# A change to a kernel

A Trainium2 kernel in Tile. Each change is traced through the code before it is run; then its result is given, and at the end why.

## The inputs

From the reference program:

~~~python
D_MODEL = 1024
BATCH = 1
SEQ = 1024
DEPTH = 1
CTX_LEN = 256
GRID_W = 64
N_MIXERS = 3
ALPHA = (2 * DEPTH) ** 0.25
BETA = (8 * DEPTH) ** -0.25
LN_EPS = 1e-6
RMS_EPS = 1e-6
N_MOD = 6
FFN_HIDDEN = -(-8 * D_MODEL // (3 * 256)) * 256
POOL_WINDOWS = (2, 4, 8, 16)
N_POOL_GROUPS = len(POOL_WINDOWS)
POOL_GROUP_DIM = D_MODEL // N_POOL_GROUPS
HGRN_HEAD_DIM = 128
HGRN_HEADS = D_MODEL // HGRN_HEAD_DIM
HGRN_CHUNK = 64
NA_HEAD_DIM = 64
NA_HEADS = D_MODEL // NA_HEAD_DIM
NA_ROWS = 8
NA_COLS = 16
NA_QBLOCK = 16
NA_KBAND = 32
N_POOL_LAYERS = len(range(0, DEPTH, N_MIXERS))
N_HGRN_LAYERS = len(range(1, DEPTH, N_MIXERS))
N_NA_LAYERS = len(range(2, DEPTH, N_MIXERS))
DEPTH_2 = 2
EPS = 1e-6
DA_HEADS = 8
DA_QK_DIM = 64
DA_V_DIM = 2 * DA_QK_DIM
DA_WIDTH = DA_HEADS * DA_V_DIM
Q_BLOCK = 128
ML_HEADS = 4
ML_QK_DIM = 128
ML_V_DIM = 256
ML_WIDTH = ML_HEADS * ML_V_DIM
ML_CHUNK = 128
CONV_WIDTH = 4
SG_GROUPS = 8
SG_CHUNK = 128
SG_WIDTH = 2 * D_MODEL
def setup_inputs(seed=0):
    out = dict(first_inputs(seed))
    for name, value in second_inputs(seed + 1).items():
        if name != "x":
            out[name + "_2"] = value
    return out
def setup_inputs(seed=0):
    import zlib
    import numpy as np
    out = dict(_drawn_inputs(seed))
    spreads = {}
    factors = {'pool_scale': 8.0,
     'l0_b_igate_2': 64.0,
     'l0_conv_b_2': 4.337,
     'l0_lambda_k2_2': 7.049,
     'l1_sg_norm_g_2': 3.525}
    for name, (base, spread) in spreads.items():
        noise = np.random.default_rng([zlib.crc32(name.encode()), seed]).standard_normal(out[name].shape)
        drawn = base * np.exp(spread * noise) if base else spread * noise
        out[name] = __import__('jax').numpy.asarray(drawn.astype(out[name].dtype))
    for name, factor in factors.items():
        out[name] = (out[name] * factor).astype(out[name].dtype)
    return out
~~~

## The kernel

This version passes the check below. Parts that the changes do not touch are left out, as marked.

~~~python
import math
from contextlib import ExitStack
import numpy as np
import concourse.bacc as bacc
import concourse.bass as bass
import concourse.tile as tile
from concourse import mybir
from concourse.bass_utils import run_bass_kernel_spmd
F32 = mybir.dt.float32
F32R = mybir.dt.float32r
BF16 = mybir.dt.bfloat16
AF = mybir.ActivationFunctionType
# ... lines 13 to 16 left out
P = 128
S = 1024
D = 1024
KD = D // P
NT = S // P
F = 2816
NF = F // P
ALPHA = 2.0 ** 0.25
EPS = 1e-6
WINDOWS = (2, 4, 8, 16)
PAD = 8
LAM_INIT = 0.8 - 0.6 * math.exp(-0.3 * 0)
# ... lines 29 to 41 stand in the diff
        cnt = np.clip(t + hi + 1, 0, S) - np.clip(t - lo, 0, S)
        a[:, C_FAC + g * NT:C_FAC + (g + 1) * NT] = (w / cnt).reshape(NT, P).T
# ... lines 44 to 53 stand in the diff
    dbg = dbg or {}
    const = es.enter_context(tc.tile_pool(name="const", bufs=1))
    dram = es.enter_context(tc.tile_pool(name="dram", bufs=1, space=DRAM))
    htp = es.enter_context(tc.tile_pool(name="htp", bufs=1))
    wp = es.enter_context(tc.tile_pool(name="wp", bufs=2))
    ps = es.enter_context(tc.tile_pool(name="ps", bufs=2, space=PSUM))
    def dtile(name, shape):
        if name in dbg:
            return dbg[name]
        return dram.tile(shape, F32, name=name, tag=name)
    x2_d = dtile("x2_d", [S, D])
    h1_d = dtile("h1_d", [S, D])
    y0_d = dtile("y0_d", [2048, S])
# ... lines 67 to 83 stand in the diff
        def __init__(self, name):
            self.hi = [htp.tile([P, KD, 512], F32R, name=f"{name}_hi{h}", tag=f"hi{h}") for h in range(2)]
            self.lo = [htp.tile([P, KD, 512], F32R, name=f"{name}_lo{h}", tag=f"lo{h}") for h in range(2)]
    def load_w(srcs, scale=None):
        hi = wp.tile([P, KD, 256], F32R, name="whi", tag="whi")
        lo = wp.tile([P, KD, 256], F32R, name="wlo", tag="wlo")
        for kk in range(2):
            raw = wp.tile([P, 4, 256], F32, name="wraw", tag="wraw", bufs=3)
            c0 = 0
            for s in srcs:
                c = s.shape[1]
                nc.sync.dma_start(
                    out=raw[:, :, c0:c0 + c],
                    in_=s[kk * 512:(kk + 1) * 512, :].rearrange("(k p) c -> p k c", p=P))
                c0 += c
            ksl = slice(kk * 4, kk * 4 + 4)
            nc.scalar.activation(out=hi[:, ksl, :], in_=raw, func=AF.Copy)
            nc.vector.tensor_tensor(out=lo[:, ksl, :], in0=raw, in1=hi[:, ksl, :].bitcast(F32), op=ALU.subtract)
        return hi, lo
    def load_wo(src, j, scale=None, row=None):
        hi = wp.tile([P, 2, D], F32R, name="wohi", tag="whi")
        lo = wp.tile([P, 2, D], F32R, name="wolo", tag="wlo")
        for b in range(2):
            raw = wp.tile([P, D], F32, name="wraw", tag="wraw", bufs=3)
            nc.sync.dma_start(out=raw, in_=src[(2 * j + b) * P:(2 * j + b + 1) * P, :])
            if row is not None:
                nc.gpsimd.tensor_tensor(out=raw, in0=raw, in1=row, op=ALU.mult)
            if scale is None:
                nc.scalar.activation(out=hi[:, b, :], in_=raw, func=AF.Copy)
                nc.vector.tensor_tensor(out=lo[:, b, :], in0=raw, in1=hi[:, b, :].bitcast(F32), op=ALU.subtract)
            else:
                sc = scale(2 * j + b)
                nc.scalar.activation(out=hi[:, b, :], in_=raw, func=AF.Identity, scale=sc)
                nc.vector.scalar_tensor_tensor(out=lo[:, b, :], in0=raw, scalar=sc, in1=hi[:, b, :].bitcast(F32),
                                               op0=ALU.mult, op1=ALU.subtract)
        return hi, lo
    def t_unit(o, w, c0, ht, half, c=P):
        whi, wlo = w
# ... lines 122 to 126 left out
    def n_unit(o, w, ht, t):
        whi, wlo = w
        h, ts = t // 4, slice((t % 4) * P, (t % 4 + 1) * P)
# ... lines 130 to 136 left out
            o = ps.tile([P, 2, 256], F32, name="mm", tag="mm")
# ... lines 138 to 140 left out
    def split_into(ht, t, src, tmp, pool_lo):
        h, ts = t // 4, slice((t % 4) * P, (t % 4 + 1) * P)
        for d in range(2):
            tp = ps.tile([P, 4, P], F32, name="tp", tag="x")
            for k in range(4):
                nc.tensor.transpose(tp[:, k, :], src[:, (4 * d + k) * P:(4 * d + k + 1) * P], ident)
            ksl = slice(4 * d, 4 * d + 4)
            hi, lo = ht.hi[h][:, ksl, ts], ht.lo[h][:, ksl, ts]
            if d in pool_lo:
                f = tmp[:, d * 512:(d + 1) * 512].rearrange("p (k t) -> p k t", k=4)
                nc.scalar.activation(out=f, in_=tp, func=AF.Copy)
                nc.scalar.activation(out=hi, in_=f, func=AF.Copy)
                nc.gpsimd.tensor_tensor(out=lo, in0=f, in1=hi.bitcast(F32), op=ALU.subtract)
            else:
                nc.scalar.activation(out=hi, in_=tp, func=AF.Copy)
# ... lines 156 to 171 stand in the diff
    put_rows(R_CB, v1(A["l0_conv_b_2"]))
# ... lines 173 to 199 stand in the diff
            nmod[0] += 1
            for kk in range(2):
                nc.sync.dma_start(out=m[:, 4 * kk:4 * kk + 4, :],
                                  in_=mw[kk * 512:(kk + 1) * 512, ch * D + j * 512:ch * D + (j + 1) * 512]
                                  .rearrange("(k p) c -> p k c", p=P))
            return m
        def mod_cols(ch, bias, name):
            o = ps.tile([P, KD], F32, name="mc", tag="mm")
            for j in range(2):
                m = mod_piece(ch, j)
                for b in range(4):
                    for k in range(KD):
                        nc.tensor.matmul(o[:, 4 * j + b:4 * j + b + 1], lhsT=m[:, k, b * P:(b + 1) * P],
                                         rhs=s_c[:, k:k + 1], start=(k == 0), stop=(k == KD - 1))
# ... lines 214 to 243 stand in the diff
                step *= 2
                cur = win
            ws = cur[:, PAD - lo:PAD - lo + S]
            ed = st.tile([P, 16], F32, name="ed", bufs=2)
            cc = C_CNT + g * 16
            nc.vector.tensor_tensor(out=ed[:, :8], in0=xT[:, PAD:PAD + 8], in1=cst[:, cc:cc + 8], op=ALU.mult)
            nc.vector.tensor_tensor(out=ed[:, 8:], in0=xT[:, PAD + S - 8:PAD + S], in1=cst[:, cc + 8:cc + 16],
                                    op=ALU.mult)
            body = xT[:, PAD:PAD + S]
            nc.vector.scalar_tensor_tensor(out=body, in0=body, scalar=-float(w), in1=ws, op0=ALU.mult, op1=ALU.add)
            nc.vector.tensor_tensor(out=body[:, :8], in0=ed[:, :8], in1=ws[:, :8], op=ALU.add)
            nc.vector.tensor_tensor(out=body[:, S - 8:], in0=ed[:, 8:], in1=ws[:, S - 8:], op=ALU.add)
        pw = wp.tile([P, KD, 256], F32, name="pw", tag="wlo")
        nc.sync.dma_start(out=pw, in_=A["pool_w"][0].rearrange("g (k p) d -> p (g k) d", p=P))
        for g, w in enumerate(WINDOWS):
            nc.vector.tensor_scalar(out=r4[:, 0, g * 256:(g + 1) * 256], in0=r4[:, 0, g * 256:(g + 1) * 256],
                                    scalar1=1.0 / w, scalar2=None, op0=ALU.mult)
        for b in range(KD):
# ... lines 262 to 288 stand in the diff
                nc.vector.bn_stats(out=bs[:, i, :], in_=x[:, i * 512:(i + 1) * 512])
# ... lines 290 to 305 stand in the diff
                    gs = slice(g * 256, (g + 1) * 256)
                    yf = st.tile([P, 256], F32, name="yf", bufs=2)
                    nc.scalar.activation(out=yf, in_=y[:, gs], func=AF.Identity,
                                         scale=cst[:, C_FAC + g * NT + t:C_FAC + g * NT + t + 1])
                    nc.vector.scalar_tensor_tensor(out=a[:, gs], in0=a[:, gs], scalar=ALPHA, in1=yf,
                                                   op0=ALU.mult, op1=ALU.add)
            else:
                nc.vector.scalar_tensor_tensor(out=a, in0=a, scalar=ALPHA, in1=y, op0=ALU.mult, op1=ALU.add)
            mv = const.tile([P, 2], F32, name="mv", bufs=2)
# ... lines 315 to 320 stand in the diff
                for k in range(4):
                    nc.tensor.transpose(tp[:, k, :], a[:, (4 * d + k) * P:(4 * d + k + 1) * P], ident)
# ... lines 323 to 351 stand in the diff
                    t_unit(og, wg, b * P, ht, half)
                    sg = ff.tile([P, 512], F32, name="sg", bufs=2)
                    nc.scalar.activation(out=sg, in_=og, func=AF.Silu)
                    ou = ps.tile([P, 512], F32, name="mm", tag="mm")
                    t_unit(ou, wu, b * P, ht, half)
                    nc.vector.tensor_tensor(out=sg, in0=sg, in1=ou, op=ALU.mult)
                    nc.scalar.activation(out=ph[:, hs], in_=sg, func=AF.Copy)
# ... lines 359 to 384 stand in the diff
                        nc.tensor.matmul(o[:, ds_], lhsT=ph[:, ts], rhs=wlo[:, b, ds_], start=False, stop=False)
                    for d in range(2):
                        ds_ = slice(d * 512, (d + 1) * 512)
# ... lines 388 to 394 stand in the diff
                nmr = const.tile([P, 1], F32, name="nmr", bufs=2)
                nc.vector.scalar_tensor_tensor(out=nmr, in0=mv[:, 0:1], scalar=-1.0, in1=mv[:, 1:2],
                                               op0=ALU.mult, op1=ALU.mult)
# ... lines 398 to 408 stand in the diff
                A["l0_post_g_2"], x2_d, A["l1_pre_g_2"], h1_d, (hh := HT("ho")))
    ht = hh
    odd_mixer(tc, locals())
    out_product(tc, locals(), "o1", y1_d, A["l1_w_out_2"], None, A["l1_post_g_2"], h1_d, None, out, None)
    es.close()
def pre_norm(nc, const, junk, rsqrt, hn, split_into, ht, t, a, grow, tmp, pool_lo):
    ss = const.tile([P, 1], F32, name="ss", bufs=2)
    nc.scalar.activation(out=junk, in_=a, func=AF.Square, accum_out=ss)
    nc.vector.tensor_scalar(out=ss, in0=ss, scalar1=1.0 / D, scalar2=EPS, op0=ALU.mult, op1=ALU.add)
    rsqrt(ss, ss)
    nc.vector.scalar_tensor_tensor(out=hn, in0=a, scalar=ss, in1=grow, op0=ALU.mult, op1=ALU.mult)
    split_into(ht, t, hn, tmp, pool_lo)
def even_mixer(tc, L):
    nc = tc.nc
    A, ht, ps, const, dram, cols, ident, identb, maskb, upper = (
        L[n] for n in ("A", "ht", "ps", "const", "dram", "cols", "ident", "identb", "maskb", "upper"))
    load_w, t_unit, n_product, rsqrt, bcast, junk, wp = (
        L[n] for n in ("load_w", "t_unit", "n_product", "rsqrt", "bcast", "junk", "wp"))
# ... lines 427 to 439 stand in the diff
        nc.sync.dma_start(out=gb[0:4, :], in_=A["l0_b_igate_2"].rearrange("(h o) -> h o", o=1))
        nc.sync.dma_start(out=gb[4:8, :], in_=A["l0_b_fgate_2"].rearrange("(h o) -> h o", o=1))
        gtmp = ev.tile([P, 2048], F32, name="gtmp", tag="og")
        gts = gtmp[0:8, 0:S]
        for half in range(2):
            o = ps.tile([P, 512], F32, name="mm", tag="mm")
            t_unit(o[0:8, :], (gwh, gwl), 0, ht, half, c=8)
            nc.vector.tensor_scalar(out=gts[:, half * 512:(half + 1) * 512], in0=o[0:8, :], scalar1=gb,
                                    scalar2=None, op0=ALU.add)
        nc.gpsimd.dma_start(out=gt_d, in_=gts)
        R = 32
# ... lines 451 to 460 left out
        tp = ps.tile([P, R], F32, name="tp", tag="x")
# ... lines 462 to 504 left out
        mc = const.tile([R, 2], F32, name="mc2")
# ... lines 506 to 516 left out
        tp = ps.tile([P, 3, R], F32, name="tp", tag="x")
# ... lines 518 to 538 left out
            o = ps.tile([P, 512], F32, name="mm", tag="mm")
# ... lines 540 to 559 left out
        for pair in range(4):
            vn = ev.tile([P, NT, 257], F32, name="vn", tag="vn")
            zs = ev.tile([P, NT, 256], F32, name="zs", tag="zs")
            for hh in range(2):
# ... lines 564 to 572 left out
                if hh == 0:
                    wz = load_w([w_in[:, E_Z + pair * 256:E_Z + (pair + 1) * 256]])
                    def ev_z(pr, o):
                        th = ev.tile([P, 2, 256], F32, name="th", tag="th", bufs=2)
# ... lines 577 to 581 left out
                yn = ev.tile([P, NT, P], F32, name="yn", tag="yn", bufs=1)
                for ib in range(2):
                    ob = ps.tile([P, 4, P], F32, name="ob", tag="x")
                    for ii in range(4):
# ... lines 586 to 612 left out
                        for j0 in range(0, i + 1, 4):
                            j1 = min(j0 + 4, i + 1)
                            tp = ps.tile([P, 4, P], F32, name="tp", tag="x")
# ... lines 616 to 623 left out
                    for ii in range(4):
                        nc.scalar.activation(out=junk[:, 0:P], in_=ob[:, ii, :], func=AF.Square, accum_out=ss[:, ii:ii + 1])
                    nc.vector.reciprocal(out=ri, in_=s0[:, 0, 4 * ib:4 * ib + 4])
                    nc.vector.tensor_tensor(out=ss, in0=ss, in1=ri, op=ALU.mult)
                    nc.vector.tensor_tensor(out=ss, in0=ss, in1=ri, op=ALU.mult)
                    nc.vector.tensor_scalar(out=ss, in0=ss, scalar1=1.0 / P, scalar2=EPS, op0=ALU.mult, op1=ALU.add)
                    rsqrt(fa, ss)
                    nc.vector.tensor_tensor(out=fa, in0=fa, in1=ri, op=ALU.mult)
                    for ii in range(4):
                        t = 4 * ib + ii
                        nc.vector.scalar_tensor_tensor(out=yn[:, t, :], in0=ob[:, ii, :], scalar=fa[:, ii:ii + 1],
                                                       in1=zs[:, t, hh * P:(hh + 1) * P], op0=ALU.mult, op1=ALU.mult)
                    tp = ps.tile([P, 4, P], F32, name="tp", tag="x")
                    for ii in range(4):
# ... lines 638 to 644 stand in the diff
            for i in range(2):
                blk = i * 4 + h
                xp = ev.tile([P, S + 4], F32, name="xp", tag=f"f{i}")
                nc.vector.memset(xp[:, 0:3], 0.0)
                for half in range(2):
                    o = ps.tile([P, 512], F32, name="mm", tag="mm")
                    t_unit(o, wqk, i * P, ht, half)
                    nc.scalar.activation(out=xp[:, 3 + half * 512:3 + (half + 1) * 512], in_=o, func=AF.Copy)
                cv = ev.tile([P, S], F32, name="cv", tag=f"f{2 + i}")
                cw = lambda j: cols[:, R_CW + j * 8 + blk:R_CW + j * 8 + blk + 1]
                nc.vector.tensor_scalar(out=cv, in0=xp[:, 0:S], scalar1=cw(0), scalar2=cols[:, R_CB + blk:R_CB + blk + 1],
                                        op0=ALU.mult, op1=ALU.add)
                for j in range(1, 4):
                    nc.vector.scalar_tensor_tensor(out=cv, in0=xp[:, j:j + S], scalar=cw(j), in1=cv,
                                                   op0=ALU.mult, op1=ALU.add)
                th = ev.tile([P, S], F32, name="cth", tag=f"pe{i}", bufs=2)
# ... lines 661 to 674 left out
            nc.gpsimd.affine_select(out=dm, in_=dm, pattern=[[0, NT], [1, P]], base=0, channel_multiplier=-1,
                                    compare_op=ALU.is_ge, fill=0.0)
# ... lines 677 to 684 left out
            wo = load_w([w_in[:, E_MO + h * 256:E_MO + (h + 1) * 256]])
# ... lines 686 to 690 left out
            def ev_z(pr, o):
                th = ev.tile([P, 2, 256], F32, name="th", tag="th", bufs=2)
# ... lines 693 to 706 left out
            for c in range(NT):
# ... lines 708 to 713 left out
                if c < NT - 1:
                    tp = ps.tile([P, P], F32, name="tp", tag="x")
# ... lines 716 to 735 left out
            nc.vector.tensor_scalar(out=ss, in0=ss, scalar1=0.25 / 256, scalar2=EPS, op0=ALU.mult, op1=ALU.add)
            rsqrt(fa, ss)
            nc.vector.scalar_tensor_tensor(out=fa, in0=fa, scalar=0.5, in1=rc, op0=ALU.mult, op1=ALU.mult)
            for c in range(NT):
                nc.vector.scalar_tensor_tensor(out=og[:, c, :], in0=og[:, c, :], scalar=fa[:, c:c + 1],
                                               in1=zs[:, c, :], op0=ALU.mult, op1=ALU.mult)
            for e in range(2):
                for g4 in range(2):
                    tp = ps.tile([P, 4, P], F32, name="tp", tag="x")
                    for i in range(4):
                        nc.tensor.transpose(tp[:, i, :], og[:, 4 * g4 + i, e * P:(e + 1) * P], ident)
# ... lines 747 to 753 stand in the diff
    load_w, t_unit, n_product, rsqrt, bcast, junk, wp = (
        L[n] for n in ("load_w", "t_unit", "n_product", "rsqrt", "bcast", "junk", "wp"))
    y1_d = L["y1_d"]
    w_in = A["l1_w_in_2"]
    with tc.tile_pool(name="od", bufs=1, reuse_waits="tile") as od:
        vn = [od.tile([P, NT, 256], F32, name=f"v{b}", tag=f"v{b}") for b in range(8)]
        sv = const.tile([P, NT, 8], F32, name="sv")
        for b in range(8):
            w = load_w([w_in[:, 2048 + b * 256:2048 + (b + 1) * 256]])
            def ev_v(pr, o):
                dst = vn[b][:, 2 * pr:2 * pr + 2, :]
                nc.scalar.activation(out=dst, in_=o, func=AF.Gelu_apprx_tanh)
# ... lines 766 to 771 left out
        for g4 in range(2):
            tp = ps.tile([P, 4, P], F32, name="tp", tag="x")
# ... lines 774 to 787 left out
        for e2 in range(8):
            wu = load_w([w_in[:, e2 * 256:(e2 + 1) * 256]])
            wz = load_w([w_in[:, 4096 + e2 * 256:4096 + (e2 + 1) * 256]])
            for b in range(2):
                e = 2 * e2 + b
                for half in range(2):
                    o = ps.tile([P, 512], F32, name="mm", tag="mm")
# ... lines 795 to 797 left out
                    o = ps.tile([P, 512], F32, name="mm", tag="mm")
                    t_unit(o, wz, b * P, ht, half)
                    th = od.tile([P, 512], F32, name="th", bufs=2)
                    nc.scalar.activation(out=th, in_=o, func=AF.Tanh, scale=0.5)
                    nc.vector.scalar_tensor_tensor(out=th, in0=th, scalar=1.0, in1=o, op0=ALU.add, op1=ALU.mult)
                    nc.vector.scalar_tensor_tensor(out=u, in0=u, scalar=0.5, in1=th, op0=ALU.mult, op1=ALU.mult)
                    o = ps.tile([P, 4, P], F32, name="vs", tag="x")
                    for i in range(4):
                        nc.tensor.matmul(o[:, i, :], lhsT=vn[e2][:, 4 * half + i, b * P:(b + 1) * P], rhs=ws[:, e2, :],
                                         start=True, stop=True)
                    y = od.tile([P, 512], F32, name="y", bufs=2)
                    nc.vector.scalar_tensor_tensor(out=y.rearrange("p (c t) -> p c t", c=4), in0=o,
                                                   scalar=cols[:, R_SG + e:R_SG + e + 1],
# ... lines 811 to 832 stand in the diff
                raw = op.tile([P, S], F32, name="yr", tag="yr", bufs=2)
                r0 = (2 * j + b) * P
                nc.sync.dma_start(out=raw, in_=y_d[r0:r0 + P, :])
                yh = op.tile([P, S], F32R, name="yh", tag="yh", bufs=4)
                yl = op.tile([P, S], F32R, name="yl", tag="yl", bufs=4)
# ... lines 838 to 849 stand in the diff
                        nc.tensor.matmul(o[:, ds_], lhsT=yh[:, ts], rhs=wlo[:, b, ds_], start=False, stop=False)
                    for d in range(2):
# ... lines 852 to 862 stand in the diff
                ss = const.tile([P, 1], F32, name="ss", bufs=2)
                nc.scalar.activation(out=junk, in_=a, func=AF.Square, accum_out=ss)
                nc.vector.tensor_scalar(out=ss, in0=ss, scalar1=1.0 / D, scalar2=EPS, op0=ALU.mult, op1=ALU.add)
# ... lines 866 to 874 stand in the diff
        "l0_ml_head_g_2", "l0_w_out_2", "l0_post_g_2", "l1_pre_g_2", "l1_w_in_2", "l1_sg_norm_g_2",
        "l1_w_spatial_2", "l1_b_spatial_2", "l1_w_out_2", "l1_post_g_2"]
def kernel(**inputs):
    nc = bacc.Bacc("TRN2", target_bir_lowering=False, num_devices=1)
    arrays, aps = {}, {}
    for name in _INS:
        a = np.ascontiguousarray(inputs[name])
        arrays[f"in_{name}"] = a
        aps[name] = nc.dram_tensor(f"in_{name}", a.shape, mybir.dt.from_np(a.dtype), kind="ExternalInput").ap()
    cst = shape_constants()
    arrays["in_cst"] = cst
    aps["cst"] = nc.dram_tensor("in_cst", cst.shape, F32, kind="ExternalInput").ap()
    out = nc.dram_tensor("out", (1, S, D), F32, kind="ExternalOutput").ap()
# ... lines 888 to 891 left out
~~~

## The check

Each version is built for the chip and then run in the instruction-level simulator with its race detector on. The run must end, and the outputs must be finite and agree with the reference within bounds. A version can fail by a data race, a semaphore race, a deadlock, NaN or inf, wrong values, a read of memory that it has not written, or a refusal by the build. The simulator fills memory that was never written with NaN and refuses most reads of bytes that still belong to an earlier tile. Tile gives a tile its slot at its first write; tiles of one tag take their slots in the order in which the code first writes them, while other ready work may be reordered; a deadlock over slots is found when the kernel is built.

## Change 1, to the kernel above

~~~diff
--- before.py
+++ after.py
@@ -29,13 +29,12 @@
 ML_SCALE = 4.0 * math.sqrt(128.0)
 E_Q, E_K, E_V, E_Z = 0, 1024, 2048, 3072
 E_MQ, E_MK, E_MV, E_G, E_MO, E_MZ = 4096, 4608, 5120, 6144, 6152, 7176
-C_ID, C_U, C_MASK, C_FAC, C_CNT, NCONST = 0, 128, 256, 384, 448, 512
+C_ID, C_U, C_FAC, C_CNT, NCONST = 0, 128, 256, 288, 352
 def shape_constants():
     a = np.zeros((P, NCONST), np.float32)
     i = np.arange(P)
     a[:, C_ID:C_ID + P] = np.eye(P)
     a[:, C_U:C_U + P] = i[:, None] <= i[None, :]
-    a[:, C_MASK:C_MASK + P] = np.where(i[None, :] <= i[:, None], 0.0, -1e30)
     t = np.arange(S)
     for g, w in enumerate(WINDOWS):
         lo, hi = w // 2, w - 1 - w // 2
@@ -44,10 +43,14 @@
         a[:, C_CNT + g * 16:C_CNT + g * 16 + 8] = -cnt[None, :8]
         a[:, C_CNT + g * 16 + 8:C_CNT + g * 16 + 16] = -cnt[None, -8:]
     return a
-R_C, R_SC1, R_SH2, R_SC2, R_LG, R_LB, R_CW, R_CB, R_DG, R_MG, R_SG, NROWS = (
-    0, 8, 16, 24, 32, 40, 48, 80, 88, 89, 91, 107)
-class Ctx:
-    pass
+R_C, R_SC1, R_G1, R_SH2, R_SC2, R_G2, R_LG, R_LB, R_CW, R_CB, R_DG, R_MG, R_SG, NROWS = (
+    0, 8, 16, 24, 32, 40, 48, 56, 64, 96, 104, 105, 107, 123)
+def visit(j, n):
+    if j < n - 2:
+        return [(j, t) for t in range(NT)]
+    if j < n - 1:
+        return []
+    return [(g, t) for half in range(2) for g in (n - 2, n - 1) for t in range(4 * half, 4 * half + 4)]
 def build(tc, A, out, dbg=None):
     nc = tc.nc
     es = ExitStack()
@@ -67,17 +70,30 @@
     y1_d = dtile("y1_d", [2048, S])
     gt_d = dtile("gt_d", [8, S])
     mx_d = dtile("mx_d", [32, P])
+    accp = es.enter_context(ExitStack())
+    accp_ = accp.enter_context(tc.tile_pool(name="accp", bufs=1, side="right"))
+    acc = [accp_.tile([P, D], F32, name=f"acc{t}", tag=f"acc{t}") for t in range(NT)]
+    g2row = accp_.tile([P, D], F32, name="g2row")
+    rows = const.tile([P, P], F32, name="rows", tag="dg", bufs=2)
+    nc.vector.memset(rows, 0.0)
+    nc.gpsimd.dma_start(out=rows[R_C:R_C + 8, :], in_=A["c"].rearrange("o (k p) -> (o k) p", p=P))
     cst = const.tile([P, NCONST], F32, name="cst")
-    nc.sync.dma_start(out=cst, in_=A["cst"])
+    nc.scalar.dma_start(out=cst, in_=A["cst"])
+    for t in range(NT):
+        nc.sync.dma_start(out=acc[t], in_=A["x"][0, t * P:(t + 1) * P, :])
     ident = cst[:, C_ID:C_ID + P]
     upper = cst[:, C_U:C_U + P]
     identb = const.tile([P, P], BF16, name="identb")
     maskb = const.tile([P, P], BF16, name="maskb")
     nc.vector.tensor_copy(identb, ident)
-    nc.vector.tensor_copy(maskb, cst[:, C_MASK:C_MASK + P])
+    nc.gpsimd.memset(maskb, 0.0)
+    nc.gpsimd.affine_select(out=maskb, in_=maskb, pattern=[[-1, P]], base=0, channel_multiplier=1,
+                            compare_op=ALU.is_ge, fill=-1e30)
     mhalf = const.tile([P, 8], F32, name="mhalf")
     nc.vector.memset(mhalf, -0.5)
     junk = const.tile([P, S], BF16, name="junk")
+    ones = const.tile([P, P], F32, name="ones")
+    nc.vector.memset(ones, 1.0)
     def rsqrt(o, v):
         nc.gpsimd.tensor_tensor(out=o, in0=v, in1=mhalf[:v.shape[0], :v.shape[1]], op=ALU.pow)
     class HT:
@@ -156,16 +172,12 @@
                 nc.vector.tensor_tensor(out=lo, in0=tp, in1=hi.bitcast(F32), op=ALU.subtract)
     def bcast(dst, src):
         nc.sync.dma_start(out=dst, in_=src.partition_broadcast(P))
-    rows = const.tile([P, P], F32, name="rows")
-    nc.vector.memset(rows, 0.0)
     mw, mb = A["mod_w"][0], A["mod_b"]
     def put_rows(r, src):
-        nc.sync.dma_start(out=rows[r:r + src.shape[0], :], in_=src)
+        nc.gpsimd.dma_start(out=rows[r:r + src.shape[0], :], in_=src)
     v8 = lambda ap: ap.rearrange("o (k p) -> (o k) p", p=P)
     v1 = lambda ap: ap.rearrange("(k p) -> k p", p=P)
-    put_rows(R_C, v8(A["c"]))
-    put_rows(R_SC1, v8(mb[:, D:2 * D]))
-    put_rows(R_SH2, v8(mb[:, 3 * D:5 * D]))
+    put_rows(R_SC1, v8(mb[:, D:6 * D]))
     put_rows(R_LG, v8(A["ln_g"][0, 0:1, :]))
     put_rows(R_LB, v8(A["ln_b"][0, 0:1, :]))
     put_rows(R_CW, v8(A["l0_conv_w_2"]))
@@ -173,27 +185,21 @@
     put_rows(R_DG, v1(A["l0_da_head_g_2"]))
     put_rows(R_MG, v1(A["l0_ml_head_g_2"]))
     put_rows(R_SG, v1(A["l1_sg_norm_g_2"]))
+    tp = ps.tile([P, 8], F32, name="tp", tag="x")
+    nc.tensor.transpose(tp, rows[0:8, :], ident[0:8, 0:8])
+    s_c = const.tile([P, KD], F32, name="s_c")
+    nc.scalar.activation(out=s_c, in_=tp, func=AF.Silu)
     cols = const.tile([P, P], F32, name="cols")
     tp = ps.tile([P, P], F32, name="tp", tag="x")
     nc.tensor.transpose(tp, rows, ident)
     nc.vector.tensor_copy(cols, tp)
-    s_c = const.tile([P, KD], F32, name="s_c")
-    nc.scalar.activation(out=s_c, in_=cols[:, R_C:R_C + 8], func=AF.Silu)
     wog = const.tile([P, 3], F32, name="wog")
     nc.vector.tensor_scalar(out=wog[:, 0:1], in0=cols[:, R_DG:R_DG + 1], scalar1=0.5 * (1.0 - LAM_INIT),
                             scalar2=None, op0=ALU.mult)
     nc.vector.tensor_scalar(out=wog[:, 1:3], in0=cols[:, R_MG:R_MG + 2], scalar1=0.5, scalar2=None, op0=ALU.mult)
-    accp = tc.tile_pool(name="accp", bufs=1)
-    accp_ = accp.__enter__()
-    acc = [accp_.tile([P, D], F32, name=f"acc{t}", tag=f"acc{t}") for t in range(NT)]
-    g2row = accp_.tile([P, D], F32, name="g2row")
     with tc.tile_pool(name="st", bufs=1) as st:
-        xs = acc
-        for t in range(NT):
-            nc.sync.dma_start(out=xs[t], in_=A["x"][0, t * P:(t + 1) * P, :])
         r4 = wp.tile([P, 2, D], F32, name="r4", tag="whi")
         nc.scalar.dma_start(out=r4[:, 0, :], in_=A["pool_scale"][0:1, :].partition_broadcast(P))
-        nc.scalar.dma_start(out=r4[:, 1, :], in_=mb[0:1, 2 * D:3 * D].partition_broadcast(P))
         nmod = [0]
         def mod_piece(ch, j):
             m = htp.tile([P, KD, 512], F32, name="mw", tag=("hi0", "lo0", "hi1", "lo1")[nmod[0] % 4])
@@ -214,30 +220,39 @@
             r = const.tile([P, KD], F32, name=name)
             nc.vector.tensor_tensor(out=r, in0=o, in1=bias, op=ALU.add)
             return r
+        def row_of(col, dst):
+            for j in range(2):
+                o = ps.tile([P, 4, P], F32, name="mr", tag="mm")
+                for b in range(4):
+                    dg = const.tile([P, P], F32, name="dg", tag="dg", bufs=2)
+                    nc.vector.tensor_scalar(out=dg, in0=ident, scalar1=col[:, 4 * j + b:4 * j + b + 1], scalar2=None,
+                                            op0=ALU.mult)
+                    nc.tensor.matmul(o[:, b, :], lhsT=ones, rhs=dg, start=True, stop=True)
+                nc.vector.tensor_copy(dst(j), o.rearrange("p b c -> p (b c)"))
         sc1 = mod_cols(1, cols[:, R_SC1:R_SC1 + 8], "sc1")
         sc1p = const.tile([P, KD], F32, name="sc1p")
         nc.vector.tensor_scalar(out=sc1p, in0=sc1, scalar1=1.0, scalar2=None, op0=ALU.add)
-        pT = []
-        for b in range(KD):
-            xT = st.tile([P, S + 2 * PAD], F32, name=f"xT{b}", tag=f"xT{b}")
-            nc.gpsimd.memset(xT[:, 0:PAD], 0.0)
-            nc.gpsimd.memset(xT[:, PAD + S:], 0.0)
-            pT.append(xT)
-        for h in range(2):
-            for b in (7, 6, 5, 4, 3, 2, 1, 0):
-                tp = ps.tile([P, 4, P], F32, name="tp", tag="x")
-                for i in range(4):
-                    nc.tensor.transpose(tp[:, i, :], xs[4 * h + i][:, b * P:(b + 1) * P], ident)
-                nc.scalar.activation(out=pT[b][:, PAD + h * 512:PAD + (h + 1) * 512], in_=tp, func=AF.Copy)
+        pT = st.tile([P, KD, S + 2 * PAD], F32, name="pT")
+        nc.gpsimd.memset(pT[:, :, 0:PAD], 0.0)
+        nc.gpsimd.memset(pT[:, :, PAD + S:], 0.0)
+        for t in range(NT):
+            tp = ps.tile([P, KD, P], F32, name="tp8", tag="s")
+            for b in range(KD):
+                nc.tensor.transpose(tp[:, b, :], acc[t][:, b * P:(b + 1) * P], ident)
+            for i in range(2):
+                nc.scalar.activation(out=pT[:, 4 * i:4 * i + 4, PAD + t * P:PAD + (t + 1) * P],
+                                     in_=tp[:, 4 * i:4 * i + 4, :], func=AF.Copy)
         for b in (7, 6, 5, 4, 3, 2, 1, 0):
             g = b // 2
             w = WINDOWS[g]
             lo = w // 2
-            eng = nc.gpsimd if b in (7, 5, 3) else nc.vector
-            xT = pT[b]
+            pool = b in (7, 5)
+            eng = nc.gpsimd if pool else nc.vector
+            xT = pT[:, b, :]
             cur, n = xT, S + 2 * PAD
             step = 1
-            win = wp.tile([P, S + 2 * PAD], F32, name="win", tag="wraw", bufs=3)
+            win = (wp if pool else st).tile([P, S + 2 * PAD], F32, name="win", tag="wraw" if pool else "win",
+                                            bufs=3 if pool else 1)
             while step < w:
                 eng.tensor_tensor(out=win[:, :n - step], in0=cur[:, :n - step], in1=cur[:, step:n], op=ALU.add)
                 n -= step
@@ -262,27 +277,12 @@
             g = b // 2
             nc.vector.scalar_tensor_tensor(out=pw[:, b, :], in0=pw[:, b, :], scalar=sc1p[:, b:b + 1],
                                            in1=r4[:, 0, g * 256:(g + 1) * 256], op0=ALU.mult, op1=ALU.mult)
-        for j in range(2):
-            m = mod_piece(2, j)
-            o = ps.tile([P, 512], F32, name="mr", tag="mm")
-            for k in range(KD):
-                nc.tensor.matmul(o, lhsT=s_c[:, k:k + 1].to_broadcast([P, P]), rhs=m[:, k, :],
-                                 start=(k == 0), stop=(k == KD - 1))
-            g1 = r4[:, 1, j * 512:(j + 1) * 512]
-            nc.vector.tensor_tensor(out=g1, in0=o, in1=g1, op=ALU.add)
-            for b in range(4 * j, 4 * j + 4):
-                g = b // 2
-                nc.vector.tensor_tensor(out=pw[:, b, :], in0=pw[:, b, :], in1=r4[:, 1, g * 256:(g + 1) * 256],
-                                        op=ALU.mult)
-        sc2 = mod_cols(4, cols[:, R_SC2:R_SC2 + 8], "sc2")
-        sh2 = mod_cols(3, cols[:, R_SH2:R_SH2 + 8], "sh2")
-        ht = HT("h")
-        hG = const.tile([P, KD], F32, name="hG")
-        hB = const.tile([P, KD], F32, name="hB")
-        nc.vector.tensor_scalar(out=sc2, in0=sc2, scalar1=1.0, scalar2=None, op0=ALU.add)
-        nc.vector.tensor_tensor(out=hG, in0=sc2, in1=cols[:, R_LG:R_LG + 8], op=ALU.mult)
-        nc.vector.tensor_tensor(out=hB, in0=sc2, in1=cols[:, R_LB:R_LB + 8], op=ALU.mult)
-        nc.vector.tensor_tensor(out=hB, in0=hB, in1=sh2, op=ALU.add)
+        g1 = mod_cols(2, cols[:, R_G1:R_G1 + 8], "g1")
+        row_of(g1, lambda j: r4[:, 1, j * 512:(j + 1) * 512])
+        for b in range(KD):
+            g = b // 2
+            nc.vector.tensor_tensor(out=pw[:, b, :], in0=pw[:, b, :], in1=r4[:, 1, g * 256:(g + 1) * 256],
+                                    op=ALU.mult)
         def ln_stats(x, mv):
             bs = const.tile([P, 2, 6], F32, name="bs", bufs=2)
             for i in range(2):
@@ -290,16 +290,12 @@
             nc.vector.bn_aggr(out=mv, in_=bs)
             nc.vector.tensor_scalar(out=mv[:, 1:2], in0=mv[:, 1:2], scalar1=EPS, scalar2=None, op0=ALU.add)
             rsqrt(mv[:, 1:2], mv[:, 1:2])
-        arow = st.tile([P, 2, D], F32, name="arow")
-        bcast(arow[:, 0, :], A["ln_g"][0, 0:1, :])
-        bcast(arow[:, 1, :], A["ln_b"][0, 0:1, :])
-        nc.scalar.mul(arow, arow, ALPHA)
         for t in range(NT):
             a = acc[t]
             y = ps.tile([P, D], F32, name="yp", tag="s")
             for g in range(4):
                 for k in range(2):
-                    nc.tensor.matmul(y[:, g * 256:(g + 1) * 256], lhsT=pT[2 * g + k][:, PAD + t * P:PAD + (t + 1) * P],
+                    nc.tensor.matmul(y[:, g * 256:(g + 1) * 256], lhsT=pT[:, 2 * g + k, PAD + t * P:PAD + (t + 1) * P],
                                      rhs=pw[:, 2 * g + k, :], start=(k == 0), stop=(k == 1))
             if t in (0, NT - 1):
                 for g in range(4):
@@ -315,6 +311,18 @@
             ln_stats(a, mv)
             nc.vector.tensor_scalar(out=a, in0=a, scalar1=mv[:, 0:1], scalar2=mv[:, 1:2],
                                     op0=ALU.subtract, op1=ALU.mult)
+        sc2 = mod_cols(4, cols[:, R_SC2:R_SC2 + 8], "sc2")
+        sh2 = mod_cols(3, cols[:, R_SH2:R_SH2 + 8], "sh2")
+        ht = HT("h")
+        hG = const.tile([P, KD], F32, name="hG")
+        hB = const.tile([P, KD], F32, name="hB")
+        nc.vector.tensor_scalar(out=sc2, in0=sc2, scalar1=1.0, scalar2=None, op0=ALU.add)
+        nc.vector.tensor_tensor(out=hG, in0=sc2, in1=cols[:, R_LG:R_LG + 8], op=ALU.mult)
+        nc.vector.tensor_tensor(out=hB, in0=sc2, in1=cols[:, R_LB:R_LB + 8], op=ALU.mult)
+        nc.vector.tensor_tensor(out=hB, in0=hB, in1=sh2, op=ALU.add)
+        first = [load_w([A["ffn_w_in"][0][:, 0:256]])]
+        for t in range(NT):
+            a = acc[t]
             h, ts = t // 4, slice((t % 4) * P, (t % 4 + 1) * P)
             for d in range(2):
                 tp = ps.tile([P, 4, P], F32, name="tp", tag="x")
@@ -323,29 +331,41 @@
                 hf = st.tile([P, 4, P], F32, name="hf", bufs=2)
                 for k in range(4):
                     kk = 4 * d + k
-                    nc.scalar.activation(out=hf[:, k, :], in_=tp[:, k, :], func=AF.Identity,
-                                         scale=hG[:, kk:kk + 1], bias=hB[:, kk:kk + 1])
+                    if k % 2:
+                        nc.scalar.activation(out=hf[:, k, :], in_=tp[:, k, :], func=AF.Identity,
+                                             scale=hG[:, kk:kk + 1], bias=hB[:, kk:kk + 1])
+                    else:
+                        nc.vector.tensor_scalar(out=hf[:, k, :], in0=tp[:, k, :], scalar1=hG[:, kk:kk + 1],
+                                                scalar2=hB[:, kk:kk + 1], op0=ALU.mult, op1=ALU.add)
                 ksl = slice(4 * d, 4 * d + 4)
-                nc.vector.tensor_copy(ht.hi[h][:, ksl, ts], hf)
+                nc.scalar.activation(out=ht.hi[h][:, ksl, ts], in_=hf, func=AF.Copy)
                 nc.vector.tensor_tensor(out=ht.lo[h][:, ksl, ts], in0=hf, in1=ht.hi[h][:, ksl, ts].bitcast(F32),
                                         op=ALU.subtract)
+        arow = st.tile([P, 2, D], F32, name="arow")
+        bcast(arow[:, 0, :], A["ln_g"][0, 0:1, :])
+        bcast(arow[:, 1, :], A["ln_b"][0, 0:1, :])
+        nc.scalar.mul(arow, arow, ALPHA)
+        for a in acc:
             nc.gpsimd.tensor_tensor(out=a, in0=a, in1=arow[:, 0, :], op=ALU.mult)
             nc.gpsimd.tensor_tensor(out=a, in0=a, in1=arow[:, 1, :], op=ALU.add)
     with tc.tile_pool(name="ff", bufs=1, reuse_waits="tile") as ff:
         w_in, w_out = A["ffn_w_in"][0], A["ffn_w_out"][0]
+        for tag in ("ph", "pl"):
+            ff.tile([P, S], F32R, name="first_" + tag, tag=tag, bufs=4)
         nrow = [ff.tile([P, D], F32, name=f"nrow{i}", tag=f"nrow{i}") for i in range(3)]
         bcast(nrow[0], A["ln_g"][0, 1:2, :])
         bcast(nrow[1], A["ln_b"][0, 1:2, :])
         bcast(nrow[2], A["l0_pre_g_2"].rearrange("(o d) -> o d", o=1))
         NG = NF // 2
         hn_t = HT("hn")
+        parts = []
         for j in range(NG):
-            wg = load_w([w_in[:, j * 256:(j + 1) * 256]])
+            wg = first[0] if j == 0 else load_w([w_in[:, j * 256:(j + 1) * 256]])
             wu = load_w([w_in[:, F + j * 256:F + (j + 1) * 256]])
             prod = []
             for b in range(2):
-                ph = ff.tile([P, S], F32R, name="ph", tag="ph", bufs=3)
-                pl = ff.tile([P, S], F32R, name="pl", tag="pl", bufs=3)
+                ph = ff.tile([P, S], F32R, name="ph", tag="ph", bufs=4)
+                pl = ff.tile([P, S], F32R, name="pl", tag="pl", bufs=4)
                 for half in range(2):
                     hs = slice(half * 512, (half + 1) * 512)
                     og = ps.tile([P, 512], F32, name="mm", tag="mm")
@@ -359,26 +379,30 @@
                     nc.vector.tensor_tensor(out=pl[:, hs], in0=sg, in1=ph[:, hs].bitcast(F32), op=ALU.subtract)
                 prod.append((ph, pl))
             if j == 0:
-                r4 = ff.tile([P, D], F32, name="r4g", tag="hn")
-                bcast(r4, mb[0:1, 5 * D:6 * D])
+                o = ps.tile([P, KD], F32, name="mc", tag="x")
                 for i in range(4):
-                    m0 = wp.tile([P, 4, 256], F32, name="mw0", tag="wraw", bufs=3)
-                    m1 = wp.tile([P, 4, 256], F32, name="mw1", tag="wraw", bufs=3)
-                    o = ps.tile([P, 256], F32, name="mr", tag="mm")
-                    for kk, m in enumerate((m0, m1)):
+                    ms = []
+                    for kk in range(2):
+                        m = wp.tile([P, 4, 256], F32, name="mw2", tag="wraw", bufs=3)
                         nc.sync.dma_start(out=m, in_=mw[kk * 512:(kk + 1) * 512, 5 * D + i * 256:5 * D + (i + 1) * 256]
                                           .rearrange("(k p) c -> p k c", p=P))
-                        for k in range(4):
-                            nc.tensor.matmul(o, lhsT=s_c[:, 4 * kk + k:4 * kk + k + 1].to_broadcast([P, P]), rhs=m[:, k, :],
-                                             start=(kk + k == 0), stop=(kk * 4 + k == 7))
-                    nc.vector.tensor_tensor(out=g2row[:, i * 256:(i + 1) * 256], in0=o,
-                                            in1=r4[:, i * 256:(i + 1) * 256], op=ALU.add)
-            whi, wlo = load_wo(w_out, j, row=g2row)
-            for t in range(NT):
+                        ms.append(m)
+                    for b in range(2):
+                        for k in range(KD):
+                            nc.tensor.matmul(o[:, 2 * i + b:2 * i + b + 1], lhsT=ms[k // 4][:, k % 4, b * P:(b + 1) * P],
+                                             rhs=s_c[:, k:k + 1], start=(k == 0), stop=(k == KD - 1))
+                g2 = const.tile([P, KD], F32, name="g2")
+                nc.vector.tensor_tensor(out=g2, in0=o, in1=cols[:, R_G2:R_G2 + 8], op=ALU.add)
+                row_of(g2, lambda j: g2row[:, j * 512:(j + 1) * 512])
+            parts.append(prod)
+            order = visit(j, NG)
+            wo = {g: load_wo(w_out, g, row=g2row) for g in sorted({g for g, _ in order})}
+            for jj, t in order:
+                prod_, (whi, wlo) = parts[jj], wo[jj]
                 o = ps.tile([P, D], F32, name="op", tag="s")
                 ts = slice(t * P, (t + 1) * P)
                 for b in range(2):
-                    ph, pl = prod[b]
+                    ph, pl = prod_[b]
                     for d in range(2):
                         ds_ = slice(d * 512, (d + 1) * 512)
                         nc.tensor.matmul(o[:, ds_], lhsT=ph[:, ts], rhs=whi[:, b, ds_], start=(b == 0), stop=False)
@@ -388,7 +412,7 @@
                         nc.tensor.matmul(o[:, ds_], lhsT=pl[:, ts], rhs=whi[:, b, ds_], start=False, stop=(b == 1))
                 a = acc[t]
                 nc.vector.tensor_tensor(out=a, in0=a, in1=o, op=ALU.add)
-                if j < NG - 1:
+                if jj < NG - 1:
                     continue
                 mv = const.tile([P, 2], F32, name="mv", bufs=2)
                 ln_stats(a, mv)
@@ -398,11 +422,11 @@
                 nc.scalar.activation(out=a, in_=a, func=AF.Identity, scale=mv[:, 1:2], bias=nmr)
                 nc.vector.tensor_tensor(out=a, in0=a, in1=nrow[0], op=ALU.mult)
                 nc.gpsimd.tensor_tensor(out=a, in0=a, in1=nrow[1], op=ALU.add)
-                nc.gpsimd.dma_start(out=x2_d[t * P:(t + 1) * P, :], in_=a)
+                nc.sync.dma_start(out=x2_d[t * P:(t + 1) * P, :], in_=a)
                 hn = ff.tile([P, D], F32, name="hn", tag="hn", bufs=1)
-                pre_norm(nc, const, junk, rsqrt, hn, split_into, hn_t, t, a, nrow[2], a, (0, 1))
+                pre_norm(nc, const, junk, rsqrt, hn, split_into, hn_t, t, a, nrow[2], a, ())
         ht = hn_t
-    accp.__exit__(None, None, None)
+    accp.close()
     even_mixer(tc, locals())
     out_product(tc, locals(), "o0", y0_d, A["l0_w_out_2"],
                 lambda blk: wog[:, 0:1] if blk < 8 else wog[:, 1 + blk % 2:2 + blk % 2],
@@ -427,13 +451,13 @@
     y0_d, gt_d, mx_d = L["y0_d"], L["gt_d"], L["mx_d"]
     w_in = A["l0_w_in_2"]
     with tc.tile_pool(name="ev", bufs=1, reuse_waits="tile") as ev:
-        for tag, n, w_ in (("f0", 1, S + 4), ("f1", 1, S + 4), ("f4", 1, S), ("pe0", 2, S), ("pe1", 2, S), ("yn", 1, S),
-                           ("th", 2, 512)):
+        for tag, n, w_ in (("f0", 1, S + 4), ("f1", 1, S + 4), ("f4", 1, S), ("f2", 1, S), ("f3", 1, S), ("f5", 1, S),
+                           ("pe0", 2, S), ("pe1", 2, S), ("yn", 1, S), ("th", 2, 512)):
             ev.tile([P, w_], F32, name="first_" + tag, tag=tag, bufs=n)
-        gw = ev.tile([P, KD, 8], F32, name="gw")
+        gw = const.tile([P, KD, 8], F32, name="gw")
         nc.sync.dma_start(out=gw, in_=w_in[:, E_G:E_G + 8].rearrange("(k p) c -> p k c", p=P))
-        gwh = ev.tile([P, KD, 8], F32R, name="gwh")
-        gwl = ev.tile([P, KD, 8], F32R, name="gwl")
+        gwh = const.tile([P, KD, 8], F32R, name="gwh")
+        gwl = const.tile([P, KD, 8], F32R, name="gwl")
         nc.vector.tensor_copy(gwh, gw)
         nc.vector.tensor_tensor(out=gwl, in0=gw, in1=gwh.bitcast(F32), op=ALU.subtract)
         gb = const.tile([8, 1], F32, name="gb")
@@ -638,7 +662,7 @@
                         nc.tensor.transpose(tp[:, ii, :], yn[:, 4 * ib + ii, :], ident)
                     yt = ev.tile([P, 512], F32, name="yt", tag="yt", bufs=2)
                     nc.scalar.activation(out=yt, in_=tp, func=AF.Copy)
-                    nc.gpsimd.dma_start(out=y0_d[h * P:(h + 1) * P, ib * 512:(ib + 1) * 512], in_=yt)
+                    nc.scalar.dma_start(out=y0_d[h * P:(h + 1) * P, ib * 512:(ib + 1) * 512], in_=yt)
         for h in range(4):
             wqk = load_w([w_in[:, E_MQ + h * P:E_MQ + (h + 1) * P], w_in[:, E_MK + h * P:E_MK + (h + 1) * P]])
             qk = []
@@ -747,7 +771,7 @@
                     yt = ev.tile([P, 512], F32, name="yt", tag="yt", bufs=2)
                     nc.scalar.activation(out=yt, in_=tp, func=AF.Copy)
                     r0 = 1024 + h * 256 + e * P
-                    nc.gpsimd.dma_start(out=y0_d[r0:r0 + P, g4 * 512:(g4 + 1) * 512], in_=yt)
+                    nc.scalar.dma_start(out=y0_d[r0:r0 + P, g4 * 512:(g4 + 1) * 512], in_=yt)
 def odd_mixer(tc, L):
     nc = tc.nc
     A, ht, ps, const, cols, ident, upper = (L[n] for n in ("A", "ht", "ps", "const", "cols", "ident", "upper"))
@@ -811,22 +835,25 @@
                                                    in1=bb[:, e2:e2 + 1, :].to_broadcast([P, 4, P]),
                                                    op0=ALU.mult, op1=ALU.add)
                     nc.vector.tensor_tensor(out=y, in0=y, in1=u, op=ALU.mult)
-                    nc.gpsimd.dma_start(out=y1_d[e * P:(e + 1) * P, half * 512:(half + 1) * 512], in_=y)
+                    nc.sync.dma_start(out=y1_d[e * P:(e + 1) * P, half * 512:(half + 1) * 512], in_=y)
 def out_product(tc, L, name, y_d, w_out, wscale, post_g, res_d, pre_g, dst, ht):
     nc = tc.nc
     ps, const, load_wo, rsqrt, bcast, junk, split_into = (
         L[n] for n in ("ps", "const", "load_wo", "rsqrt", "bcast", "junk", "split_into"))
     row = lambda v: v.rearrange("(o d) -> o d", o=1)
     with tc.tile_pool(name=name, bufs=1, reuse_waits="tile") as op:
-        for tag, n in (("yr", 2), ("yh", 4), ("yl", 4)):
-            op.tile([P, S], F32, name="first_" + tag, tag=tag, bufs=n)
+        op.tile([P, S], F32, name="first_yr", tag="yr", bufs=2)
+        pg = op.tile([P, D], F32, name="pg")
+        if pre_g is not None:
+            ng = op.tile([P, D], F32, name="ng")
+        for tag in ("yh", "yl"):
+            op.tile([P, S], F32R, name="first_" + tag, tag=tag, bufs=4)
         acc = [op.tile([P, D], F32, name=f"{name}a{t}", tag=f"a{t}") for t in range(NT)]
-        pg = op.tile([P, D], F32, name="pg")
         bcast(pg, row(post_g))
         if pre_g is not None:
-            ng = op.tile([P, D], F32, name="ng")
             bcast(ng, row(pre_g))
         NG = 8
+        parts = []
         for j in range(NG):
             yb = []
             for b in range(2):
@@ -838,12 +865,13 @@
                 nc.scalar.activation(out=yh, in_=raw, func=AF.Copy)
                 nc.vector.tensor_tensor(out=yl, in0=raw, in1=yh.bitcast(F32), op=ALU.subtract)
                 yb.append((yh, yl))
-            whi, wlo = load_wo(w_out, j, scale=wscale)
-            for t in range(NT):
+            parts.append((yb, *load_wo(w_out, j, scale=wscale)))
+            for jj, t in visit(j, NG):
+                yb_, whi, wlo = parts[jj]
                 ts = slice(t * P, (t + 1) * P)
                 o = ps.tile([P, D], F32, name="op", tag="s")
                 for b in range(2):
-                    yh, yl = yb[b]
+                    yh, yl = yb_[b]
                     for d in range(2):
                         ds_ = slice(d * 512, (d + 1) * 512)
                         nc.tensor.matmul(o[:, ds_], lhsT=yh[:, ts], rhs=whi[:, b, ds_], start=(b == 0), stop=False)
@@ -852,11 +880,11 @@
                         ds_ = slice(d * 512, (d + 1) * 512)
                         nc.tensor.matmul(o[:, ds_], lhsT=yl[:, ts], rhs=whi[:, b, ds_], start=False, stop=(b == 1))
                 a = acc[t]
-                if j == 0:
+                if jj == 0:
                     nc.scalar.activation(out=a, in_=o, func=AF.Copy)
                 else:
                     nc.vector.tensor_tensor(out=a, in0=a, in1=o, op=ALU.add)
-                if j < NG - 1:
+                if jj < NG - 1:
                     continue
                 res = op.tile([P, D], F32, name="res", tag="res", bufs=2)
                 nc.sync.dma_start(out=res, in_=res_d[ts, :])
@@ -866,9 +894,9 @@
                 rsqrt(ss, ss)
                 nc.vector.scalar_tensor_tensor(out=a, in0=a, scalar=ss, in1=pg, op0=ALU.mult, op1=ALU.mult)
                 (nc.vector if t == NT - 1 else nc.gpsimd).tensor_tensor(out=a, in0=a, in1=res, op=ALU.add)
-                nc.gpsimd.dma_start(out=dst[ts, :], in_=a)
+                nc.sync.dma_start(out=dst[ts, :], in_=a)
                 if ht is not None:
-                    pre_norm(nc, const, junk, rsqrt, res, split_into, ht, t, a, ng, a, (1,))
+                    pre_norm(nc, const, junk, rsqrt, res, split_into, ht, t, a, ng, a, ())
 _INS = ["x", "c", "mod_w", "mod_b", "ln_g", "ln_b", "ffn_w_in", "ffn_w_out", "pool_w", "pool_scale",
         "l0_pre_g_2", "l0_w_in_2", "l0_b_igate_2", "l0_b_fgate_2", "l0_conv_w_2", "l0_conv_b_2",
         "l0_lambda_q1_2", "l0_lambda_k1_2", "l0_lambda_q2_2", "l0_lambda_k2_2", "l0_da_head_g_2",
~~~

### Trace

**Step 1. Hunks in order.**
- Constants: `C_MASK` goes, `NCONST` becomes 352, the row table is renumbered, `visit` is added, `Ctx` is removed.
- Setup: `accp` opens early with `side="right"`; `rows` takes tag `dg` (2 slots); `cst` loads on the scalar queue; `acc[t]` loads early; `maskb` is built by GpSimd; `ones` is added.
- Rows: `mb[:, D:6 * D]` goes in as one block; `s_c` comes from its own transpose in tag `x`.
- Pool stage: `pT` is one tile, `tp8` sits in PSUM tag `s`, `win` is split between `wp` and `st`, `row_of` is added, and g1 is made through columns.
- Norm: the loop is split in two; sc2 and sh2 move later; `first` is loaded early; `arow` moves last.
- FFN: `ph` and `pl` get four slots, g2 goes through columns, and the last two groups are visited together.
- Even mixer: reserved tags are added; `gw`, `gwh`, `gwl` move to `const`; stores move to the scalar queue.
- Odd mixer and `out_product`: stores go on sync, allocation order changes, `visit` is used, and `pool_lo` is `()`.

**Step 2. Do the constant columns and rows still line up?** Identity is 0..127 and upper is 128..255. FAC needs 4*8 = 32 columns, 256..287. CNT needs 4*16 = 64, 288..351. `NCONST` 352 fits exactly. The block `mb[:, D:6 * D]` is 40 rows from row 8: chunk 1 at 8, chunk 2 at 16 (`R_G1`), chunk 3 at 24 (`R_SH2`), chunk 4 at 32 (`R_SC2`), chunk 5 at 40 (`R_G2`), ending at 48 = `R_LG`. Conv takes 64..95, then 96, 104, 105..106 and 107..122. All agree.

**Step 3. Does the new mask equal the old?** The value is p - i, kept at 0 where it is >= 0 and filled with -1e30 where i > p. The old rule was 0 for i <= p. It is the same table. Both GpSimd instructions touch the same partitions, so the Trainium skill's GPSIMD page, which warns about partitions written by a different core, raises no hazard here, and Tile adds its wait.

**Step 4. Is `s_c` right, and can `rows` be lost to `dg`?** `rows[0:8, :]` is [8,128], the identity slice is [8,8], and the output is [128,8]. The rows were zeroed and then loaded from `c`. `rows` is first in tag `dg`; the first `dg` takes slot 2, and the second needs slot 1, free after `nc.tensor.transpose(tp, rows, ident)`, far earlier and dependent on no `dg`. No cycle.

**Step 5. Does `row_of` compute a broadcast row?** `dg` is a diagonal holding col values; `ones` transposed times `dg` puts col[c] at column c on every partition. Four 128-column outputs fill one bank, each with `start=True`. The PSUM page says that clears written-bits over the bank but not data, and nothing accumulates afterwards, so earlier blocks survive. For g1, j = 0 and 1 cover r4 columns 0..511 and 512..1023 before the multiply on `pw` reads them; the removed bias DMA is replaced by `cols[:, R_G1:R_G1 + 8]`. For g2, `o` columns 2i+b run 0..7, each group finishing k = 0..7 before the next start. Column 2i+b corresponds to channels (2i+b)*128, matching i*256 + b*128.

**Step 6. The combined `pT`.** Trip t=0: eight transposes of 512 bytes fill 4 KiB, two banks of tag `s`; each ACTIVATE reads one bank into columns 8..135 of four blocks. t=3 writes 392..519; t=7 writes 904..1031. Pads 0..7 and 1032..1039 are zeroed, so all 1040 columns are written. PSUM stays at 2+2+4 = 8 banks. Blocks 7 and 5 use GpSimd on SBUF only, with two `wraw` slots; the others share one `st` slot in turn.

**Step 7. `mod_piece` slots.** sc1 uses hi0, lo0; g1 uses hi1, lo1; sc2 uses hi0, lo0; sh2 uses hi1, lo1. `HT("h")` is first written after all of those, so each slot's previous readers come earlier.

**Step 8. The split norm loop.** The first loop normalises all `acc[t]`, the second transposes them, and GpSimd scales `a` only afterwards. The order is right. `tp` is now read by Vector for k = 0, 2 and Scalar for k = 1, 3 in one bank. Is that a collision? The PSUM page counts read against read, but both readers use one Tile tensor, and same-bank accesses of two engines within a tensor are serialised. `tensor_scalar` has two fp32 pointer scalars, which is legal. ACT rounding into `ht.hi` matches `load_w`.

**Step 9. `visit` and FFN slots, n = 11.** j=0..8 visit their own eight t. j=9 returns `[]` and loads no `wo`. j=10 gives (9,0..3), (10,0..3), (9,4..7), (10,4..7). Each pair appears once, and `if jj < NG - 1` runs the tail only after both additions. `ph` holds two tiles of j=9 and two of j=10: four slots. `whi` at j=10: wg, wu, then wo[9] and wo[10] take the two slots after the `t_unit`s that precede them. At j=0 `first[0]` holds one slot and wu takes r4's, whose last reads are on `pw`. `mw2` takes eight `wraw` tiles through three slots, two live at a time. `hn_t` is first written at (10,0), after the last `t_unit` on `h`. No cycle appears.

**Step 10. `out_product`, n = 8.** parts[6] and parts[7] hold two `whi`, two `wlo`, four `yh` and four `yl`: exactly the slots. `jj == 0` writes every `acc[t]` first. With `pool_lo=()` the argument `tmp` is unused, so moving the stores of `a` to sync adds no conflicting writer.

**Step 11. Space.** FFN: ph and pl 32768, nrow 12288, sg 4096, hn 4096 = 53248, plus accp 36864 = 90112. `out_product` o0: yr 8192, yh and yl 32768, acc 32768, pg and ng 8192, res 8192 = 90112, which the kernel before the change already held. `st`: 33280 + 4160 + 128 + 2048 + 4096 + 8192 = 51904, plus 36864 = 88768, smaller. With htp 65536 and wp 16384+16384+12480, the peak is 200896, leaving about 11,900 of about 208 KiB for `const`. `const` changes: cst -640, ones +512, dg +512, gw set +768, g1 and g2 +64: 1216 more. Printed `const` tiles come to roughly 7.5 KiB; the left-out even-mixer lines may add more, so this does not close entirely.

**Step 12. Pool closing and stores.** `accp.close()` follows `ff`'s exit, and later pools take space after tile releases. DRAM tiles `x2_d`, `y0_d`, `y1_d` are tracked by Tile, so a change of queue keeps the semaphore waits.

**Step 13. Weighing.** No wrong index, lost writer, slot cycle or illegal operand was found. The riskiest new access is the delayed pair j=9, 10, closed by `bufs=4` and the order from `visit`. The remaining doubt is the unseen `const` total, a build refusal if it exceeds the limit. The forecast is a pass.

Verdict before the run: it passes the check (chance of passing: 82 in 100).

### Result

The version passed the check.

## Why change 1 passed

A near version deadlocked:

~~~text
DeadlockException: Deadlock detected!
Tile whi_4740 (needed by I-4744, InstActivation from kernel.py::116) is waiting for a slot of tag 'whi' (without tag= or offset=, a tile's tag is its name) of pool 'wp' (bufs=2); all of that tag's slots are held by whi_4730, wohi_4718.
Tile wraw_4981 (needed by I-4982, InstDMACopy from kernel.py::124) is waiting for a slot of tag 'wraw' (without tag= or offset=, a tile's tag is its name) of pool 'wp' (bufs=3); all of that tag's slots are held by wraw_4742, wraw_4746, wraw_4976.
If the tiles on a line above must be live at the same time, raise bufs= for their tag or give some of them another tag.
  line 915, in kernel: with tile.TileContext(nc) as tc:
~~~

From that version to this one:

~~~diff
--- before.py
+++ after.py
@@ -395,8 +395,9 @@
                 nc.vector.tensor_tensor(out=g2, in0=o, in1=cols[:, R_G2:R_G2 + 8], op=ALU.add)
                 row_of(g2, lambda j: g2row[:, j * 512:(j + 1) * 512])
-            whi, wlo = load_wo(w_out, j, row=g2row)
-            parts.append((prod, whi, wlo))
-            for jj, t in visit(j, NG):
-                prod_, whi, wlo = parts[jj]
+            parts.append(prod)
+            order = visit(j, NG)
+            wo = {g: load_wo(w_out, g, row=g2row) for g in sorted({g for g, _ in order})}
+            for jj, t in order:
+                prod_, (whi, wlo) = parts[jj], wo[jj]
                 o = ps.tile([P, D], F32, name="op", tag="s")
                 ts = slice(t * P, (t + 1) * P)
~~~

The easiest break was the two-slot tag `whi`, shared by `load_w` and `load_wo`. `visit` returns `[]` for j=9, so that group's product waits until j=10.

The near version called `load_wo(w_out, j, row=g2row)` on every trip, before `visit`. At j=9 it wrote a `wohi` tile whose matmuls run only in the j=10 loop. At j=10 `wg` took the second slot and `wu` had none. The message fits: `whi_4740` waits while `whi_4730` and `wohi_4718` hold the tag. Likely these are `wu` and `wg` of j=10 and the `wo` of group 9; the message does not name groups. That `wohi` could be released only after its matmuls for t = 4..7, whose outputs in tag `s` are first written after those of group 10 for t = 0..3, and those need products made with `wu`. The `wraw` line follows likely from the same stall.

Here `wo = {g: load_wo(w_out, g, row=g2row) for g in sorted({g for g, _ in order})}` loads nothing at j=9. At j=10 it loads groups 9 and 10 after the `t_unit` calls on `wg` and `wu`, whose slots they take. Of group 9's own tiles only `ph` and `pl` cross from j=9 to j=10, and `bufs=4` holds two tiles for each group.

The rule is stated in the check above, and the message agrees with it: a tile takes its slot at first write, in code order within a tag.

On a chip. No chip run of this version is shown, and a pass in the simulator leaves that open.

The trace in hindsight. The forecast was right. Step 9 decided it: j=9 "loads no `wo`", and at j=10 `wo[9]` and `wo[10]` follow the `t_unit`s. Step 13 credits only `bufs=4` and `visit`; the near version shows that the place of `load_wo` decides too.

The sums recount: 90112, 200896, about 11,900 and 1216 bytes. Step 11's word "peak" rests on left-out lines, since it never totals the even and odd mixer pools, and its `const` total was left open. The passing build settles that everything fits; the second doubt is not a fault of this version. Step 12's claim about tracked DRAM tiles rests on Tile's behaviour, and the race detector found nothing there.

To carry over. When a loop defers a group's product to a later trip, list every tile that stays live across the trips, and check in first-write order that later tiles of the same tag still get slots before the deferred reads.
